# A change to a kernel

A Trainium2 kernel in raw Bass. Each change is traced through the code before it is run; then its result is given, and at the end why.

## The inputs

From the reference program:

~~~python
D_MODEL = 1024
BATCH = 1
SEQ = 256
DEPTH = 2
GRID_W = 64
N_MIXERS = 4
GROUP_WIDTH = D_MODEL // N_MIXERS
HEAD_DIM = 64
Q_BLOCK = 128
EPS = 1e-6
NA_HEADS = GROUP_WIDTH // HEAD_DIM
NA_WIN_ROWS = 8
NA_WIN_COLS = 16
DIFF_HEADS = GROUP_WIDTH // HEAD_DIM
DIFF_QK_DIM = HEAD_DIM // 2
DIFF_V_DIM = HEAD_DIM
GQA_HEADS = GROUP_WIDTH // HEAD_DIM
GQA_KV_HEADS = GQA_HEADS // 2
ROPE_THETA = 10000.0
MLA_HEADS = GROUP_WIDTH // HEAD_DIM
MLA_Q_LORA = GROUP_WIDTH
MLA_KV_LORA = GROUP_WIDTH // 2
MLA_NOPE_DIM = HEAD_DIM
MLA_ROPE_DIM = HEAD_DIM // 2
MLA_V_DIM = HEAD_DIM
D_FF = -(-8 * D_MODEL // (3 * 256)) * 256
IN_SIZES = (
    NA_HEADS * HEAD_DIM, NA_HEADS * HEAD_DIM, NA_HEADS * HEAD_DIM,
    DIFF_HEADS * 2 * DIFF_QK_DIM, DIFF_HEADS * 2 * DIFF_QK_DIM, DIFF_HEADS * DIFF_V_DIM,
    GQA_HEADS * HEAD_DIM, GQA_KV_HEADS * HEAD_DIM, GQA_KV_HEADS * HEAD_DIM,
    MLA_Q_LORA, MLA_KV_LORA, MLA_ROPE_DIM,
)
IN_WIDTH = sum(IN_SIZES)
DEPTH_2 = 4
def setup_inputs(seed=0):
    out = dict(first_inputs(seed))
    for name, value in second_inputs(seed + 1).items():
        if name != "x":
            out[name + "_2"] = value
    return out
def setup_inputs(seed=0):
    import zlib
    import numpy as np
    out = dict(_drawn_inputs(seed))
    spreads = {}
    factors = {'diff_lambda_q2': 3.355,
     'gqa_q_norm': 6.953,
     'gqa_k_norm': 6.639,
     'mla_q_norm': 5.989,
     'mla_kv_norm': 3.4,
     'nsa_q_norm_2': 8.0,
     'nsa_k_norm_2': 8.0,
     'conv_dw_b_2': 6.227,
     'conv_ln_g_2': 4.341,
     'conv_ln_b_2': 8.0,
     'moba_q_norm_2': 8.0,
     'moba_k_norm_2': 8.0}
    for name, (base, spread) in spreads.items():
        noise = np.random.default_rng([zlib.crc32(name.encode()), seed]).standard_normal(out[name].shape)
        drawn = base * np.exp(spread * noise) if base else spread * noise
        out[name] = __import__('jax').numpy.asarray(drawn.astype(out[name].dtype))
    for name, factor in factors.items():
        out[name] = (out[name] * factor).astype(out[name].dtype)
    return out
~~~

## The kernel

This version passes the check below. Parts that the changes do not touch are left out, as marked.

~~~python
import math
from contextlib import ExitStack
import numpy as np
import concourse.bass as bass
from concourse import mybir
F32 = mybir.dt.float32
F32R = mybir.dt.float32r
I32 = mybir.dt.int32
ALU = mybir.AluOpType
ACT = mybir.ActivationFunctionType
AX_X = mybir.AxisListType.X
P = 128
S, D = 256, 1024
TT = S // P
KT = D // P
# ... lines 16 to 19 left out
PK = 4
SLOTS = 4
GRID = 64
NA_H = DF_H = GQ_H = ML_H = 4
HD = 64
# ... lines 25 to 31 left out
CH_B = 512
NSA_IN = 2584
CMP_L, CMP_STRIDE, N_CMP, GROUPS = 32, 16, 15, 2
# ... lines 35 to 44 stand in the diff
QUAD = 32
LAGS = 8
PADDED = S + TAPS + 2
SHIFTED = S + 4 * (LAGS - 1)
LAYERS = [("A", 0), ("A", 1), ("nsa", 0), ("sb", 1), ("conv", 2), ("moba", 3)]
def rope_tables(pos, width):
# ... lines 51 to 57 left out
def constant_tables():
# ... lines 59 to 61 left out
    row, col = t // GRID, t % GRID
# ... lines 63 to 77 left out
    end = np.arange(N_CMP) * CMP_STRIDE + CMP_L - 1
    second = {
        "causal": tiles(np.where(t[None, :] <= t[:, None], 0.0, NEG))[:, np.r_[0:P, S:2 * S]],
        "before": tiles(np.where(t[:, None] < t[None, :], 0.0, NEG))[:, np.r_[0:S, S + P:2 * S]],
# ... lines 82 to 89 left out
    at, where = 0, {}
# ... lines 91 to 96 left out
        self.index, self.slot, self.parts = index, slot, parts
        self.floats = sum(kt * n for _, kt, n, _ in parts)
        self.before = -1
        self.landed = 0
# ... lines 101 to 108 left out
    def add(self, parts, ring=SLOTS):
        p = Piece(len(self.pieces), (len(self.pieces) - self.ring_start) % ring, parts)
        p.before = self.holder.get(p.slot, -1)
        self.slot_count[p.slot] = self.slot_count.get(p.slot, 0) + 16 * len(parts)
        p.landed = self.slot_count[p.slot]
# ... lines 114 to 121 left out
        self.chunks, self.out, self.gain, self.layer, self.post = chunks, out, gain, layer, post
        self.order = None
# ... lines 124 to 126 left out
        self.before = None
        self.row, self.l, self.uq, self.ukv, self.cmp = row, l, uq, ukv, cmp
        self.variant, self.first, self.n, self.per, self.ups, self.downs, self.kt = variant, first, n, per, ups, downs, kt
def add_gemm(plan, w, k_rows, width, out, order=None, between=None):
    chunks = []
    kt_all = k_rows // P
    for n0 in (range(0, width, W) if order is None else [W * c for c in order]):
        n = min(W, width - n0)
        pieces = []
        for k0 in range(0, kt_all, PK):
            kt = min(PK, kt_all - k0)
# ... lines 138 to 151 left out
def make_plan(A):
# ... lines 153 to 163 left out
    for index, (kind, l) in enumerate(LAYERS):
        if kind == "A":
            norm(8 * l, index, ("post_mix_norm", l))
            latent = []
            def up_projections():
                latent.append(plan.add([(0, 2, 384, ("rows", A["mla_w_uq"][l], 0, 0))]))
                latent.append(plan.add([(0, 1, 512, ("rows", A["mla_w_ukv"][l], 0, 0))]))
            g1 = add_gemm(plan, A["w_in"][l], D, A_IN, "proj", (4, 3, 2, 1, 0), {2: up_projections})
# ... lines 172 to 185 stand in the diff
            first = len(plan.pieces)
            n = FF_A // CH_A
            gu, down = A["ffn_w_gate_up"][l], A["ffn_w_down"][l]
# ... lines 189 to 200 left out
                                        "act_hi": n, "act_lo": n, "tile_done": 2, "y_sq": 2 * TT, "x_written": 2 * TT}))
        else:
            width = {"nsa": NSA_IN, "sb": 3 * D, "conv": 2 * D, "moba": 3 * D}[kind]
# ... lines 204 to 285 left out
        yield i, list(range(2, ph.n - 1))
    yield None, [ph.n - 1]
SEMS = ["x_landed", "const_landed", "second_landed", "vec_landed", "vec_later_landed", "row_landed", "na_landed", "post_landed",
# ... lines 289 to 295 stand in the diff
    plan, phases = make_plan(A)
    with ExitStack() as ctx:
        def sb(name, shape, dt=F32):
            return ctx.enter_context(nc.sbuf_tensor(name, shape, dt))
        def ps(name, shape):
            return ctx.enter_context(nc.psum_tensor(name, shape, F32))
        sem = {name: ctx.enter_context(nc.semaphore(name)) for name in SEMS}
# ... lines 303 to 309 left out
        hT_hi = sb("hT_hi", [P, KT, S], F32R)
        hT_lo = sb("hT_lo", [P, KT, S], F32R)
        proj = sb("proj", [P, TT, 3 * D])
        tiles = sb("tiles", [P, 20, S])
        prob = sb("prob", [P, 4, TT, S])
        probT = sb("probT", [P, 2, TT * S])
# ... lines 316 to 331 left out
        subln = first_rows[:, 12 * HD:14 * HD].rearrange("p (l c) -> p l c", l=2)
        lam_rows = first_rows[:, 14 * HD:18 * HD].rearrange("p (l c) -> p l c", l=2)
        small = sb("small", [P, 224])
        norm_rstd = small[:, 184:186]
        newton = small[:, 152:184]
        ss = small[:, 2:34]
        rstd = small[:, 34:66]
        mx = small[:, 66:74]
        nmx = small[:, 74:82]
        den = small[:, 82:90]
        rec = small[:, 90:98]
        lam = small[:, 98:104]
# ... lines 344 to 349 stand in the diff
        def norm_bank(j):
            return (tr, up)[j // 2][:, j % 2, :]
        def sum_bank(ph, i, t):
            if ph.out in ("proj", "gated"):
                return acc[:, 2 * (i % 2) + t, :]
# ... lines 355 to 357 left out
        accT = acc[:, :, :].rearrange("p b (k s) -> p (b k) s", k=2)
# ... lines 359 to 367 left out
        ident = cb("ident")
# ... lines 369 to 388 left out
        def f32(ap):
            return ap.bitcast(F32)
        def col(name):
            return A_COLS[name]
        def bc(ap, shape):
            return ap.broadcast_to(shape)
# ... lines 395 to 399 left out
        for l in range(2):
            heads = gq_gain[:, l, :].rearrange("p (h c) -> p h c", c=HD)
# ... lines 402 to 417 left out
        def unit(q, k, outs, bias=None, scale=1.0, gate=None, pair=None, causal=False):
            return dict(q=q, k=k, outs=outs, bias=bias, scale=scale, gate=gate, pair=pair,
                        causal=causal)
        def score_columns(u, qt):
            return slice(P if u["causal"] and qt == 0 else S * qt, S * qt + S)
# ... lines 423 to 430 stand in the diff
        def half_rows(tile, row, rows):
            return tiles[row:row + rows, tile, :]
        def pair_steps():
            steps = []
            def pair(heads, bias=None, scale=1.0, diff=None):
                for qt in range(TT):
# ... lines 437 to 451 stand in the diff
                           HD * (t if u == 0 else 1 - t), 4 + u) for u in range(2)])
            for t in range(2):
# ... lines 454 to 459 stand in the diff
            return (up[:, :, 0:S], acc[:, 2:4, 0:S])[i % 2]
        NSA_ORDER = (0, 2, 4, 6, 1, 3, 5, 7)
        def c_share(hh):
            g = hh // 4
            return c_value[0:N_CMP, HD2 * g:HD2 * g + HD2], c_probT[:, hh // 4, hh % 4, :]
        def units_nsa():
            us = []
            for hh in NSA_ORDER:
                g = hh // 4
                for b in range(2):
# ... lines 470 to 472 left out
                    us.append(unit(tiles[:, hh, :], tiles[:, (10, 12)[b] + g, :], outs, bias=c2("causal"), causal=True,
                                   scale=float(HD2) ** -0.5, gate=gates[:, :, 8 * (b + 1) + hh], pair=(("open", "inner") if hh % 2 == 0 else ("open", "close"))[b]))
            return us
        def units_moba():
# ... lines 477 to 481 left out
            return [unit(tiles[:, hh, :], tiles[:, H2 + hh, :], outs(hh), bias=c2("causal"), causal=True,
                         scale=float(HD2) ** -0.5, pair="halves") for hh in range(H2)]
        x_tap = h[:, 0, 0:CMP_L * GROUPS * N_CMP]
# ... lines 485 to 546 left out
        def jobs_for(kind):
            def two(c, w=P, step=P):
                return [proj[:, t, c + step * i:c + step * i + w] for i in range(2) for t in range(TT)]
            if kind == "A":
                one = [proj[:, t, col("gq_k"):col("gq_k") + P] for t in range(TT)]
                ks = [[kcat[:, t, 2 * j + i, :] for i in range(2) for t in range(TT)] for j in range(2)]
                return [(two(col("df_q")), tiles[:, 4:6, :], 1.0), (two(col("df_k")), tiles[:, 6:8, :], 1.0),
                        (two(col("gq_q")), tiles[:, 8:10, :], -float(HD) ** -0.5), (one, tiles[:, 10:11, :], 1.0),
                        (two(2048, 96, 96), tiles[0:96, 11:13, :], -96.0 ** -0.5),
                        (two(2048 + 192, 96, 96), tiles[0:96, 13:15, :], -96.0 ** -0.5),
                        (ks[0], tiles[0:96, 15:17, :], 1.0), (ks[1], tiles[0:96, 17:19, :], 1.0),
                        (two(col("na_q")), tiles[:, 0:2, :], 1.0), (two(col("na_k")), tiles[:, 2:4, :], 1.0)]
            qs = [(two(2 * P * j), tiles[:, 2 * j:2 * j + 2, :], 1.0) for j in range(4)]
            if kind == "nsa":
                return qs + [(two(c), tiles[:, 8 + 2 * j:10 + 2 * j, :], 1.0)
                             for j, c in enumerate((1024, 1536, 2048, 1280))]
            if kind == "sb":
                qs = [(src, dst, float(HD2) ** -0.5) for src, dst, _ in qs]
            return qs + [(two(D + 2 * P * j), tiles[:, H2 + 2 * j:H2 + 2 * j + 2, :], 1.0) for j in range(4)]
# ... lines 566 to 649 left out
            def link(ins):
                done[0] += 1
                ins.then_inc(sem["pool_step"], 1)
                pool.wait_ge(sem["pool_step"], done[0])
# ... lines 654 to 718 left out
                pool.wait_ge(sem["pt_evac"], n["pt_evac"] + 2)
# ... lines 720 to 723 left out
                pool.wait_ge(sem["pt_evac"], n["pt_evac"] + 3)
# ... lines 725 to 757 left out
                            pool.wait_ge(sem["act_lo"], along(i, steps, lambda c: n["act_lo"] + 2 * c))
# ... lines 759 to 762 left out
                                .then_inc(sem["r2_ready"], 1)
                n.advance(ph)
        @block.scalar
        def _(act):
# ... lines 767 to 769 left out
            def link(ins):
                steps_done[0] += 1
                ins.then_inc(sem["act_step"], 1)
                act.wait_ge(sem["act_step"], steps_done[0])
# ... lines 774 to 788 left out
                        act.wait_ge(sem["hT_tr"], n["hT_tr"] + k // 2 + 1)
                    g = gain_col[:, ph.gain + k:ph.gain + k + 1]
                    nc.scalar.activation(hT_hi[:, k, :], norm_bank(k // 2)[:, S * (k % 2):S * (k % 2) + S], ACT.Copy,
                                         scale=g).then_inc(sem["hT_hi"], 1)
# ... lines 793 to 822 left out
                            act.wait_ge(sem["pt_ready"], n["pt_ready"] + 1)
# ... lines 824 to 826 left out
                            ins.then_inc(sem["pt_evac"], 1)
# ... lines 828 to 838 left out
                act.wait_ge(sem["pt_ready"], base + j + 1)
                nc.scalar.activation(padded_rows(j), pairs(tr[:, j % 2, :]), ACT.Copy).then_inc(sem["pt_evac"], 1)
# ... lines 841 to 865 left out
            def evac_job(j, dst, scale, base):
                act.wait_ge(sem["pt_ready"], base + j + 1)
                src = tr[0:dst.shape[0], j % 2, 0:dst.shape[1] * S].rearrange("p (a s) -> p a s", s=S)
                nc.scalar.activation(dst, src, ACT.Copy, scale=scale).then_inc(sem["pt_evac"], 1)
# ... lines 870 to 884 left out
                act.wait_ge(sem["pt_ready"], n["pt_ready"] + jj + 1)
# ... lines 886 to 890 left out
                act.wait_ge(sem["x_tap"], n["x_tap"] + 2 - b)
                nc.scalar.activation(aux_hi[:, 0:960], x_tap, ACT.Copy).then_inc(sem["aux_hi"], 1)
            def cmp_out(ph, b):
                act.wait_ge(sem["cmp_tr"], n["cmp_tr"] + 2 - b)
                nc.scalar.activation((c_keyT, c_valueT)[b], up[:, b, HD2:HD2 + 30], ACT.Copy)\
                    .then_inc(sem["cmp_evac"], 1)
            def cmp_raw(ph, b):
                act.wait_ge(sem["piece_used"], ph.cmp[b][1] + 1)
                nc.scalar.activation(c_raw[b], up[0:30, b, 0:HD2], ACT.Copy).then_inc(sem["cmp_raw"], 1)
# ... lines 900 to 940 left out
                    nc.scalar.activation(kcat[:, t, :, 0:HD], kv[:, :, 0:HD], ACT.Copy).then_inc(sem["kcat_a"], 1)
                act.wait_ge(sem["lam_ready"], n["lam_ready"] + 1)
                nc.scalar.activation(lam[:, 0:2], lam[:, 2:4], ACT.Exp).then_inc(sem["lam_exp"], 1)
# ... lines 944 to 956 left out
            def unit_pipeline(us, jobs, extra={}):
                with_T = [i for i, u in enumerate(us) if u["pair"] != 0]
                for i in range(len(us) + 3):
                    if i < len(us):
# ... lines 961 to 963 left out
                        for qt in range(TT):
# ... lines 965 to 967 left out
                            nc.scalar.activation(dst, src, ACT.Exp, bias=nmx[:, c:c + 1],
                                                 scale=u["scale"], accum_out=den[:, c:c + 1]).then_inc(sem["p_exp"], 1)
                    if i >= 2 and (i - 2) in with_T:
                        j = with_T.index(i - 2)
                        act.wait_ge(sem["pt_ready"], n["pt_ready"] + jobs + j + 1)
                        if j >= 2:
                            act.wait_ge(sem["o_done"], n["o_done"] + j - 1)
                        width = S + P if us[i - 2]["causal"] else TT * S
                        nc.scalar.activation(probT[:, j % 2, 0:width], tr[:, (jobs + j) % 2, 0:width], ACT.Copy)\
                            .then_inc(sem["pt_evac"], 1)
                    if i in extra:
                        extra[i]()
            def mix_out_hi(ks, n_o):
                act.wait_ge(sem["o_done"], n["o_done"] + n_o)
                for k in ks:
                    nc.scalar.activation(hT_hi[:, k, :], accT[:, k, :], ACT.Copy).then_inc(sem["hT_hi"], 1)
            def pair_exp(step, i):
                slot = i % 4
                act.wait_ge(sem["s_max"], n["s_max"] + i + 1)
                for u in range(2):
# ... lines 988 to 1029 stand in the diff
                nc.scalar.activation(gates, proj[:, :, 2560:2584], ACT.Sigmoid).then_inc(sem["gate_ready"], 1)
                cmp_out(ph, 0)
                act.wait_ge(sem["pt_ready"], n["pt_ready"] + 7)
                nc.scalar.activation(c_value[0:N_CMP, :], tr[0:N_CMP, 0, 0:2 * HD2], ACT.Copy)\
                    .then_inc(sem["pt_evac"], 1)
                nsa_job(7, 5)
                nsa_job(8, 6)
                def c_exp():
                    act.wait_ge(sem["c_sub"], n["c_sub"] + 1)
                    nc.scalar.activation(c_score, c_score, ACT.Exp, scale=float(HD2) ** -0.5).then_inc(sem["c_exp"], 1)
# ... lines 1040 to 1096 left out
                        nc.scalar.activation(hT_hi[:, k - 1, :], silu[:, k - 1, :], ACT.Copy).then_inc(sem["hT_hi"], 1)
# ... lines 1098 to 1126 left out
                        act.wait_ge(sem["g_ready"], along(i, steps, lambda c: n["g_ready"] + c + 1))
# ... lines 1128 to 1135 left out
                        act.wait_ge(sem["r2_ready"], along(i, steps, lambda c: n["r2_ready"] + jobs * c + j + 1))
                        src = (ffn_product if ph.variant == "A" else ffn_r2)[:, W * j:W * j + W]
                        nc.scalar.activation((last_hi if final else aux_hi)[:, W * j:W * j + W], src, ACT.Copy)\
                            .then_inc(sem["act_hi"], 1)
# ... lines 1140 to 1164 left out
        def _(dve):
# ... lines 1166 to 1168 left out
            def link(ins):
                done[0] += 1
                ins.then_inc(sem["dve_step"], 1)
                dve.wait_ge(sem["dve_step"], done[0])
            def mark(ins):
                done[0] += 1
                ins.then_inc(sem["dve_step"], 1)
# ... lines 1176 to 1202 left out
                    dve.wait_ge(sem["hT_hi"], n["hT_hi"] + 2 * (k // 2) + 2)
# ... lines 1204 to 1206 left out
                        in1=f32(hT_hi[:, k, :]), op0=ALU.mult, op1=ALU.subtract).then_inc(sem["hT_lo"], 1)
# ... lines 1208 to 1287 left out
                        nc.vector.tensor_scalar(nmx[:, c], mx[:, c], -u["scale"], None, ALU.mult)\
# ... lines 1289 to 1292 left out
                        dve.wait_ge(sem["p_exp"], n["p_exp"] + 2 * i)
# ... lines 1294 to 1305 left out
                                                               op0=ALU.mult, op1=ALU.add).then_inc(sem["p_norm"], 1)
                            else:
                                nc.vector.tensor_scalar(pq, pq, r, None, ALU.mult).then_inc(sem["p_norm"], 1)
# ... lines 1309 to 1312 left out
                    dve.wait_ge(sem["hT_hi"], n["hT_hi"] + 2 * (k // 2) + 2)
                    nc.vector.tensor_tensor(hT_lo[:, k, :], accT[:, k, :], f32(hT_hi[:, k, :]), ALU.subtract)\
                        .then_inc(sem["hT_lo"], 1)
# ... lines 1316 to 1318 left out
            def A_0(ph):
# ... lines 1320 to 1328 left out
                ins.then_inc(sem["prep"], 1)
            def A_1(ph):
# ... lines 1331 to 1334 left out
                root(rstd[:, 0:12], ss[:, 0:12], HD).then_inc(sem["gq_root"], 1)
                for k in range(3):
                    dve.wait_ge(sem["aux_hi"], n["aux_hi"] + (2 if k < 2 else 3))
                    g = 96 + 2 * ph.l + k if k < 2 else 100 + ph.l
                    nc.vector.scalar_tensor_tensor(
                        out=aux_lo[:, S * k:S * k + S], in0=tr[:, k // 2, S * (k % 2):S * (k % 2) + S],
                        scalar=gain_col[:, g:g + 1], in1=f32(aux_hi[:, S * k:S * k + S]), op0=ALU.mult,
                        op1=ALU.subtract).then_inc(sem["aux_lo"], 1)
            def A_2(ph):
# ... lines 1344 to 1347 left out
                nc.vector.tensor_copy(proj[:, 1, A_IN:A_IN + W], tr[:, 1, :]).then_inc(sem["lat_d"], 1)
            def A_3(ph):
# ... lines 1350 to 1352 left out
                nc.vector.tensor_reduce(lam[:, 2:4], pr, AX_X, ALU.add).then_inc(sem["lam_ready"], 1)
# ... lines 1354 to 1360 left out
            def steps_early(l):
                dve.wait_ge(sem["lam_exp"], n["lam_exp"] + 1)
                link(nc.vector.tensor_tensor(lam[:, 5:6], lam[:, 1:2], lam[:, 0:1], ALU.subtract))
                link(nc.vector.tensor_scalar(lam[:, 4:5], lam[:, 5:6], -(0.8 - 0.6 * math.exp(-0.3 * l)), None, ALU.add))
                dve.wait_ge(sem["na_ready"], n["na_ready"] + NA_H)
# ... lines 1366 to 1373 stand in the diff
                if step["bias"] is None:
                    nc.vector.tensor_reduce(nmx[:, 2 * slot:2 * slot + 2], pair_banks(i), AX_X, ALU.min)\
                        .then_inc(sem["s_max"], 1)
                else:
                    for u in range(2):
                        ins = nc.vector.tensor_tensor_reduce(
# ... lines 1380 to 1439 stand in the diff
                    dve.wait_ge(sem["heads_sq"], n["heads_sq"] + TT * s + t + 1)
                    sq = head_sq[t][:, 0:heads * HD2].rearrange("p (h c) -> p h c", c=HD2)
                    link(nc.vector.tensor_reduce(ss[:, cols[t]:cols[t] + heads], sq, AX_X, ALU.add))
                a, b = cols[0], cols[1] + heads
                root(rstd[:, a:b], ss[:, a:b], HD2).then_inc(sem["heads_root"], 1)
            def heads_rope(kind, s, t):
                views, heads, cols, gain = head_set(kind, s)
# ... lines 1447 to 1461 left out
                for a in (0, 64):
                    ins = nc.vector.tensor_tensor(part(tmp, a), part(v, 64 - a), table(128 + a, 192 + a), ALU.mult)
# ... lines 1464 to 1466 left out
            def cmp_taps(b):
                t0 = (8, 14)[b]
                dve.wait_ge(sem["pt_evac"], n["pt_evac"] + 2 - b)
# ... lines 1470 to 1474 left out
                nc.vector.tensor_tensor(dst, src, pos, ALU.add).then_inc(sem["x_tap"], 1)
            def cmp_lo(b):
                dve.wait_ge(sem["x_tap"], n["x_tap"] + 2 - b)
# ... lines 1478 to 1510 left out
                dve.wait_ge(sem["c_ready"], n["c_ready"] + 1)
# ... lines 1512 to 1517 left out
                    .then_inc(sem["c_sub"], 1)
                dve.wait_ge(sem["gate_ready"], n["gate_ready"] + 1)
# ... lines 1520 to 1537 left out
                    nc.vector.tensor_tensor(sb_logit[i], up[:, i % 2, 0:SEEN], c2("before"), ALU.add)\
# ... lines 1539 to 1555 left out
                dve.wait_ge(sem["pt_evac"], n["pt_evac"] + 4)
# ... lines 1557 to 1583 left out
                    dve.wait_ge(sem["hT_hi"], n["hT_hi"] + k + 1)
                    nc.vector.tensor_tensor(hT_lo[:, k, :], silu[:, k, :], f32(hT_hi[:, k, :]), ALU.subtract)\
                        .then_inc(sem["hT_lo"], 1)
# ... lines 1587 to 1612 left out
                            dve.wait_ge(sem["rows_done"], n["rows_done"] + 1)
                            nc.vector.tensor_copy(rstd_rows, rows_bank).then_inc(sem["rows_taken"], 1)
                            dve.wait_ge(sem["rows_taken"], n["rows_taken"] + 1)
                        dve.wait_ge(sem["piece_used"], along(i, steps, used))
                        if steps[0] > 0:
                            dve.wait_ge(sem["r2_ready"], along(i, steps, lambda c: n["r2_ready"] + c))
                            dve.wait_ge(sem["act_lo"], along(i, steps, lambda c: n["act_lo"] + c))
# ... lines 1620 to 1622 left out
                            .then_inc(sem["g_ready"], 1)
                        nc.vector.tensor_tensor(pairs(up_scaled), sums[1], factors, ALU.mult)\
                            .then_inc(sem["u_ready"], 1)
                        if steps[0] > 0:
                            next_piece(0)
                        dve.wait_ge(sem["u_ready"], along(i, steps, lambda c: n["u_ready"] + c + 1))
                        dve.wait_ge(sem["r_ready"], along(i, steps, lambda c: n["r_ready"] + c + 1))
                        nc.vector.tensor_tensor(ffn_product, gate_silu, up_scaled, ALU.mult).then_inc(sem["r2_ready"], 1)
# ... lines 1631 to 1633 left out
                        dve.wait_ge(sem["act_hi"], along(i, steps, lambda c: n["act_hi"] + jobs * c + j + 1))
# ... lines 1635 to 1637 left out
                                                ALU.subtract).then_inc(sem["act_lo"], 1)
# ... lines 1639 to 1667 left out
        def _(pe):
# ... lines 1669 to 1775 left out
            def job(j, src, base):
                if j >= 2:
                    pe.wait_ge(sem["pt_evac"], base + j - 1)
                for b, ap in enumerate(src):
                    last = nc.tensor.transpose(tr[0:ap.shape[1], j % 2, P * b:P * b + P], ap, ident)
                last.then_inc(sem["pt_ready"], 1)
# ... lines 1782 to 1853 left out
            def unit_pipeline(us, jobs, extra={}):
                with_T = [i for i, u in enumerate(us) if u["pair"] != 0]
                for i in range(len(us) + 3):
# ... lines 1857 to 1867 left out
                    if i >= 2 and (i - 2) in with_T:
                        j = with_T.index(i - 2)
                        pe.wait_ge(sem["p_norm"], n["p_norm"] + 2 * (j + 1))
                        if jobs + j >= 2:
                            pe.wait_ge(sem["pt_evac"], n["pt_evac"] + jobs + j - 1)
# ... lines 1873 to 1882 left out
                        last.then_inc(sem["pt_ready"], 1)
                    if i >= 3 and (i - 3) in with_T:
                        j = with_T.index(i - 3)
                        u = us[i - 3]
                        pe.wait_ge(sem["pt_evac"], n["pt_evac"] + jobs + j + 1)
# ... lines 1888 to 1903 left out
                        last.then_inc(sem["o_done"], 1)
                    if i in extra:
                        extra[i]()
            def mix_A(ph):
                def late_jobs():
                    pe.wait_ge(sem["evac_a"], n["evac_a"])
                    pe.wait_ge(sem["evac_d"], n["evac_d"])
# ... lines 1911 to 1922 stand in the diff
                    if i < len(steps):
                        step = steps[i]
                        if steps[i - 2]["bias"] is not None:
                            pe.wait_ge(sem["s_max"], n["s_max"] + i - 1)
# ... lines 1927 to 1966 stand in the diff
                for jj in range(2, 6):
                    job(jj, jobs[jj - 2][0], n["pt_evac"])
                cmp_turn(0)
                pe.wait_ge(sem["cmp_evac"], n["cmp_evac"] + 2)
                pe.wait_ge(sem["pt_evac"], n["pt_evac"] + 5)
# ... lines 1972 to 1974 left out
                last.then_inc(sem["pt_ready"], 1)
                pe.wait_ge(sem["evac_a"], n["evac_a"])
                pe.wait_ge(sem["evac_d"], n["evac_d"])
                pe.wait_ge(sem["pt_evac"], n["pt_evac"] + 6)
# ... lines 1979 to 1984 left out
                last.then_inc(sem["c_ready"], 1)
# ... lines 1986 to 1988 left out
                pe.wait_ge(sem["pt_evac"], n["pt_evac"] + 9)
# ... lines 1990 to 2155 left out
def kernel(**inputs):
# ... lines 2157 to 2163 left out
    for name, a in given.items():
        arrays["in_" + name] = a
        A[name] = nc.dram_tensor("in_" + name, list(a.shape), mybir.dt.from_np(a.dtype), kind="ExternalInput").ap()
# ... lines 2167 to 2171 left out
~~~

## The check

Each version is built for the chip and then run in the instruction-level simulator with its race detector on. The run must end, and the outputs must be finite and agree with the reference within bounds. A version can fail by a data race, a semaphore race, a deadlock, NaN or inf, wrong values, a read of memory that it has not written, or a refusal by the build. The simulator fills memory that was never written with NaN and refuses most reads of bytes that still belong to an earlier tile.

## Change 1, to the kernel above

~~~diff
--- before.py
+++ after.py
@@ -35,10 +35,9 @@
 TAPS = 31
 CONV_PE = 6
 PAIR_STEPS = 20
-STEP_ORDER = (4, 12, 5, 13, 6, 7, 14, 8, 9, 15, 10, 11, 0, 1, 2, 3, 16, 17, 18, 19)
+STEP_ORDER = (4, 5, 6, 7, 8, 9, 10, 11, 12, 13, 14, 15, 0, 1, 2, 3, 16, 17, 18, 19)
 TURN_LAG = 3
-NA_LAST, DF_LAST, GQ_LAST = (max(STEP_ORDER.index(i) for i in range(a, b)) for a, b in ((0, 4), (4, 12), (12, 16)))
-NA_FIRST, ML_FIRST = (min(STEP_ORDER.index(i) for i in range(a, a + 4)) for a in (0, 16))
+DIFF_TURN = 13
 STEPS_EARLY = 2
 JOBS_EARLY, JOBS_A = 8, 10
 EARLY = 4
@@ -172,14 +171,15 @@
             phases.append(g1)
             uq, ukv = latent
             c = mix_counts(units(PAIR_STEPS, PAIR_STEPS, 10))
+            c.update({"pt_evac": 10 + PAIR_STEPS // 2, "pt_evac_d": PAIR_STEPS // 2, "p_norm": 0, "o_taken": 5, "diff_sq": 1})
             c.update({"prep": 1, "lat_sq": 4, "gq_root": 1, "gq_prep": 1, "ml_prep": 1, "lat_a": 2, "lat_d": 2,
                       "na_flip": 1, "na_ready": NA_H, "aux_tr": 2, "aux_hi": 3, "aux_lo": 3,
-                      "lam_ready": 1, "lam_exp": 1, "hT_tr": 1, "kcat_a": 2, "od_ready": 1, "od_taken": 2})
+                      "lam_ready": 1, "lam_exp": 1, "hT_tr": 4, "kcat_a": 2, "od_ready": 1})
             phases.append(Phase("mixA", l=l, uq=uq, ukv=ukv, counts=c))
             g1.mix = phases[-1]
             g2 = add_gemm(plan, A["w_o"][l], D, D, "y")
             g2.row = 2 * l
-            g2.order = (4, 5, 2, 3, 0, 1, 6, 7)
+            g2.order = (2, 3, 4, 5, 0, 1, 6, 7)
             phases.append(g2)
             norm(16 + 8 * l, None, ("post_ffn_norm", l))
             plan.align()
@@ -289,7 +289,7 @@
         "out_stored", "hi_ready", "lo_ready", "piece_used", "x_written", "ss_ready", "rstd_ready", "tile_done", "y_sq", "hT_tr", "hT_hi",
         "hT_lo", "evac_a", "evac_d", "s_ready", "s_max", "p_exp", "p_norm", "pt_ready", "pt_evac", "o_done",
         "prep", "lat_sq", "gq_root", "gq_prep", "ml_prep", "lat_a", "lat_d", "tab_ready", "heads_sq", "heads_root", "heads_scaled", "aux_tr", "aux_hi", "aux_lo", "na_ready", "na_flip", "lam_ready", "lam_exp", "kcat_a", "r_ready",
-        "r2_ready", "g_ready", "u_ready", "rows_done", "rows_taken", "act_hi", "act_lo", "od_ready", "od_taken", "cmp_raw", "cmp_tr", "cmp_evac", "x_tap", "gate_ready", "c_ready", "c_sub",
+        "r2_ready", "g_ready", "u_ready", "rows_done", "rows_taken", "act_hi", "act_lo", "od_ready", "od_taken", "o_taken", "diff_sq", "pt_evac_d", "cmp_raw", "cmp_tr", "cmp_evac", "x_tap", "gate_ready", "c_ready", "c_sub",
         "c_exp", "c_prob", "c_turned", "c_turn_evac", "sb_z", "sb_n", "sb_exp", "sb_log", "sb_sp", "sb_sum", "sb_diff", "sb_prob", "pad_ready", "tap_tr", "tap_evac", "quads_ready", "rows_out", "conv_used", "diag_ready", "conv_evac", "conv_done", "mean_ready", "centred", "sq_ready",
         "var_ready", "normed", "silu_ready", "dve_step", "act_step", "pool_step", "vec_tr", "vec_evac"]
 def first_second_block(nc, A, out, conv_rows, where_both, where_first, where_second):
@@ -344,6 +344,8 @@
         gates = small[:, 104:152].rearrange("p (t b) -> p t b", t=TT)
         c_max = small[:, 186:202]
         c_rec = small[:, 202:218]
+        pair_den = small[:, 186:202]
+        pair_rec = small[:, 202:218]
         acc = ps("acc", [P, 4, W])
         tr = ps("tr", [P, 2, W])
         up = ps("up", [P, 2, W])
@@ -423,8 +425,19 @@
         def scores_of(slot):
             return prob[:, slot, :, :].rearrange("p t s -> p (t s)")
         def turn_index(j):
-            return JOBS_EARLY + j if j < STEPS_EARLY else JOBS_A + j
-        O_PLACE = {0: 0, 1: 1, 2: 2, 3: 3, 4: 0, 5: 1, 6: 2, 7: 3}
+            if j < STEPS_EARLY:
+                return JOBS_EARLY + j
+            return JOBS_A + j + (j >= DIFF_TURN)
+        def by_vector(j):
+            return j % 2 == 1
+        def evacs(index):
+            by_a, by_d = min(index + 1, JOBS_EARLY), 0
+            if index >= JOBS_EARLY + STEPS_EARLY:
+                by_a += min(index - JOBS_EARLY - STEPS_EARLY + 1, JOBS_A - JOBS_EARLY)
+            for j in range(PAIR_STEPS):
+                if turn_index(j) <= index:
+                    by_a, by_d = by_a + (not by_vector(j)), by_d + by_vector(j)
+            return by_a, by_d
         def causal_outs(dst, v_col):
             v = [proj[:, kt, v_col:v_col + HD2] for kt in range(TT)]
             return [(dst, v[0], ("columns", 0, S)), (dst[:, P:S], v[1], ("columns", S, S + P))]
@@ -437,15 +450,15 @@
                     steps.append(dict(qt=qt, heads=heads, bias=bias and [b[:, S * qt:S * qt + S] for b in bias],
                                       scale=scale, diff=diff))
             def head(q, k, v_col, row, k_tile):
-                return dict(q=q, k=k, v=[proj[:, kt, v_col:v_col + HD] for kt in range(TT)],
-                            out=accT[row:row + HD, O_PLACE[k_tile], :])
+                return dict(q=q, k=k, v=[proj[:, kt, v_col:v_col + HD] for kt in range(TT)], place=2 * (k_tile % 2) + row // HD)
             for t in range(2):
                 pair([head(half_rows(t, HD * u, HD), half_rows(2 + t, HD * u, HD), col("na_v") + HD * (2 * t + u), HD * u, t)
                       for u in range(2)], bias=[na_bias[:, 2 * t + u, :] for u in range(2)], scale=float(HD) ** -0.5)
             for hh in range(DF_H):
                 t, row = hh // 2, 64 * (hh % 2)
                 pair([dict(q=half_rows(4 + t, row + 32 * m, 32), k=half_rows(6 + t, row + 32 * m, 32),
-                           v=[proj[:, kt, col("df_v") + HD * hh:col("df_v") + HD * hh + HD] for kt in range(TT)])
+                           v=[proj[:, kt, col("df_v") + HD * hh:col("df_v") + HD * hh + HD] for kt in range(TT)],
+                           place=2 * m + hh % 2)
                       for m in range(2)], bias=[c1("dist")] * 2, scale=df_slope(hh), diff=hh)
             for t in range(2):
                 pair([head(half_rows(8 + t, HD * u, HD), half_rows(10, HD * u, HD), col("gq_v") + HD * u,
@@ -454,6 +467,18 @@
                 pair([head(tiles[0:96, 11 + 2 * t + u, :], tiles[0:96, 15 + 2 * t + u, :],
                            A_IN + 128 * (2 * t + u) + 64, HD * u, 6 + t) for u in range(2)])
             return [steps[i] for i in STEP_ORDER]
+        def den_at(i, u):
+            step = pair_steps()[i]
+            at = 8 * (i // 4 % 2) + 4 * step["qt"] + step["heads"][u]["place"]
+            return pair_den[:, at:at + 1]
+        def group_bank(g):
+            return acc[:, g % 2, :].rearrange("p (t a c) -> p t a c", t=TT, c=HD)
+        def group_cols(g):
+            at = 256 * (1, 1, 2, 0, 3)[g]
+            return h[:, :, at:at + 256]
+        def group_tiles(g):
+            at = 2 * (1, 1, 2, 0, 3)[g]
+            return slice(at, at + 2)
         def pair_bank(i, u):
             return (up[:, u, 0:S], acc[:, 2 + u, 0:S])[i % 2]
         def pair_banks(i):
@@ -988,42 +1013,37 @@
                     c, dst = 2 * slot + u, prob[:, slot, u, :]
                     src = dst if step["bias"] is not None else pair_bank(i, u)
                     nc.scalar.activation(dst, src, ACT.Exp, bias=nmx[:, c:c + 1], scale=-1.0,
-                                         accum_out=den[:, c:c + 1]).then_inc(sem["p_exp"], 1)
+                                         accum_out=den_at(i, u)).then_inc(sem["p_exp"], 1)
             def mix_A(ph):
-                def pair_out_hi(ks):
-                    for k in ks:
-                        nc.scalar.activation(hT_hi[:, k, :], accT[:, O_PLACE[k], :], ACT.Copy).then_inc(sem["hT_hi"], 1)
+                def out_hi(g, bank, turned):
+                    act.wait_ge(sem["hT_tr"], n["hT_tr"] + turned)
+                    nc.scalar.activation(hT_hi[:, group_tiles(g), :], bank.rearrange("p (k s) -> p k s", k=2), ACT.Copy)\
+                        .then_inc(sem["hT_hi"], 2)
                 steps = pair_steps()
                 for i in range(STEPS_EARLY, len(steps) + TURN_LAG + 1):
                     if i < len(steps):
                         pair_exp(steps[i], i)
-                    if 0 <= i - TURN_LAG < len(steps):
-                        j = i - TURN_LAG
-                        width = S if steps[j]["diff"] is not None else 2 * S
-                        act.wait_ge(sem["pt_ready"], n["pt_ready"] + turn_index(j) + 1)
+                    j = i - TURN_LAG
+                    if 0 <= j < len(steps) and not by_vector(j):
+                        act.wait_ge(sem["pt_ready"], n["pt_ready"] + turn_index(j) + 1 - (j >= DIFF_TURN))
                         if j >= 2:
                             act.wait_ge(sem["o_done"], n["o_done"] + j - 1)
-                        nc.scalar.activation(probT[:, j % 2, 0:width], tr[:, j % 2, 0:width], ACT.Copy)\
+                        nc.scalar.activation(probT[:, j % 2, :], tr[:, turn_index(j) % 2, :], ACT.Copy)\
                             .then_inc(sem["pt_evac"], 1)
                     if i == STEPS_EARLY + TURN_LAG - 1:
-                        for j in range(JOBS_EARLY, JOBS_A):
-                            _, dst, scale = jobs_for("A")[j]
-                            evac_job(j + STEPS_EARLY, dst, scale, n["pt_ready"])
-                    if i == GQ_LAST + 5:
-                        act.wait_ge(sem["o_done"], n["o_done"] + GQ_LAST + 1)
-                        pair_out_hi((4, 5))
-                    if i == DF_LAST + 5:
-                        act.wait_ge(sem["o_done"], n["o_done"] + DF_LAST + 1)
-                        nc.scalar.activation(h[:, 0, 0:512], acc[:, 1, :], ACT.Copy).then_inc(sem["od_taken"], 1)
-                        nc.scalar.activation(h[:, 0, 512:1024], acc[:, 1, :], ACT.Square).then_inc(sem["od_taken"], 1)
-                    if i == DF_LAST + 8:
-                        act.wait_ge(sem["hT_tr"], n["hT_tr"] + 1)
-                        pair_out_hi((2, 3))
-                    if i == NA_LAST + 6:
-                        act.wait_ge(sem["o_done"], n["o_done"] + NA_LAST + 1)
-                        pair_out_hi((0, 1))
-                act.wait_ge(sem["o_done"], n["o_done"] + PAIR_STEPS)
-                pair_out_hi((6, 7))
+                        for k in range(JOBS_EARLY, JOBS_A):
+                            _, dst, scale = jobs_for("A")[k]
+                            evac_job(k + STEPS_EARLY, dst, scale, n["pt_ready"])
+                    if i == 12:
+                        act.wait_ge(sem["o_taken"], n["o_taken"] + 2)
+                        nc.scalar.activation(group_cols(4), group_cols(1), ACT.Square).then_inc(sem["diff_sq"], 1)
+                    if i == 15:
+                        out_hi(1, tr[:, (turn_index(DIFF_TURN) - 1) % 2, :], 1)
+                    if i == 17:
+                        out_hi(2, acc[:, 0, :], 2)
+                    if i == 21:
+                        out_hi(3, acc[:, 1, :], 3)
+                out_hi(4, acc[:, 0, :], 4)
             def mix_nsa(ph):
                 for jj in range(2, 6):
                     nsa_job(jj, jj - 2)
@@ -1366,8 +1386,6 @@
                 steps = pair_steps()
                 for i in range(STEPS_EARLY):
                     pair_max(steps[i], i)
-                    if i:
-                        pair_scaled(steps[i - 1], i - 1)
             def pair_max(step, i):
                 slot = i % 4
                 dve.wait_ge(sem["s_ready"], n["s_ready"] + i + 1)
@@ -1380,60 +1398,70 @@
                             prob[:, slot, u, :], pair_bank(i, u), step["bias"][u], -step["scale"], -LOWEST, ALU.add,
                             ALU.min, nmx[:, 2 * slot + u:2 * slot + u + 1])
                     ins.then_inc(sem["s_max"], 1)
-            def pair_scaled(step, i):
-                slot = i % 4
-                c = slice(2 * slot, 2 * slot + 2)
-                dve.wait_ge(sem["p_exp"], n["p_exp"] + 2 * (i + 1))
-                link(nc.vector.reciprocal(rec[:, c], den[:, c]))
-                p0, p1 = prob[:, slot, 0, :], prob[:, slot, 1, :]
-                r0, r1 = (rec[:, 2 * slot + u:2 * slot + u + 1] for u in range(2))
-                if step["diff"] is not None:
-                    mark(nc.vector.tensor_scalar(r1, r1, lam[:, 4:5], None, ALU.mult))
-                    link(nc.vector.tensor_scalar(p0, p0, r0, None, ALU.mult))
-                    nc.vector.scalar_tensor_tensor(out=p1, in0=p1, scalar=r1, in1=p0, op0=ALU.mult, op1=ALU.add)\
-                        .then_inc(sem["p_norm"], 2)
-                else:
-                    nc.vector.tensor_scalar(p0, p0, r0, None, ALU.mult).then_inc(sem["p_norm"], 1)
-                    nc.vector.tensor_scalar(p1, p1, r1, None, ALU.mult).then_inc(sem["p_norm"], 1)
             def mix_A(ph):
                 l = ph.l
-                od = h[:, 0, 0:512].rearrange("p (a c) -> p a c", c=HD)
-                def diff_sums():
-                    dve.wait_ge(sem["od_taken"], n["od_taken"] + 2)
-                    sq = h[:, 0, 512:1024].rearrange("p (a c) -> p a c", c=HD)
-                    link(nc.vector.tensor_reduce(ss[:, 16:24], sq, AX_X, ALU.add))
+                steps = pair_steps()
+                def group_rec(g):
+                    dve.wait_ge(sem["p_exp"], n["p_exp"] + 8 * (g + 1))
+                    rec = pair_rec[:, 8 * (g % 2):8 * (g % 2) + 8]
+                    link(nc.vector.reciprocal(rec, pair_den[:, 8 * (g % 2):8 * (g % 2) + 8]))
+                    if g < 2:
+                        r1 = rec.rearrange("p (t a) -> p t a", t=TT)[:, :, 2:4]
+                        link(nc.vector.tensor_scalar(r1, r1, lam[:, 4:5], None, ALU.mult))
+                def group_out(g):
+                    dve.wait_ge(sem["o_done"], n["o_done"] + 4 * (g + 1))
+                    rec = pair_rec[:, 8 * (g % 2):8 * (g % 2) + 8].rearrange("p (t a) -> p t a", t=TT)
+                    rec = bc(rec.unsqueeze(3), [P, TT, 4, HD])
+                    dst = group_cols(4 if g < 2 else g)
+                    ins = nc.vector.tensor_tensor(dst.rearrange("p t (a c) -> p t a c", c=HD), group_bank(g), rec, ALU.mult)
+                    if g < 2:
+                        link(ins)
+                        ins = nc.vector.tensor_tensor(group_cols(1)[:, :, 128 * g:128 * g + 128], dst[:, :, 0:128],
+                                                      dst[:, :, 128:256], ALU.add)
+                    ins.then_inc(sem["o_taken"], 1)
                 def diff_root():
+                    dve.wait_ge(sem["diff_sq"], n["diff_sq"] + 1)
+                    sums = ss[:, 16:24].rearrange("p (t a) -> p t a", t=TT)
+                    link(nc.vector.tensor_reduce(sums, group_cols(4).rearrange("p t (a c) -> p t a c", c=HD), AX_X, ALU.add))
                     link(root(rstd[:, 16:24], ss[:, 16:24], HD))
                 def diff_gain():
-                    link(nc.vector.tensor_tensor(od, od, bc(rstd[:, 16:24].unsqueeze(2), [P, 8, HD]), ALU.mult))
+                    od = group_cols(1).rearrange("p t (a c) -> p t a c", c=HD)
+                    r = rstd[:, 16:24].rearrange("p (t a) -> p t a", t=TT)
+                    link(nc.vector.tensor_tensor(od, od, bc(r.unsqueeze(3), [P, TT, 4, HD]), ALU.mult))
                     keep = 1.0 - (0.8 - 0.6 * math.exp(-0.3 * l))
-                    nc.vector.scalar_tensor_tensor(out=od, in0=od, scalar=keep,
-                                                   in1=bc(subln[:, l, :].unsqueeze(1), [P, 8, HD]), op0=ALU.mult,
+                    gain = bc(subln[:, l, :].unsqueeze(1).unsqueeze(1), [P, TT, 4, HD])
+                    nc.vector.scalar_tensor_tensor(out=od, in0=od, scalar=keep, in1=gain, op0=ALU.mult,
                                                    op1=ALU.mult).then_inc(sem["od_ready"], 1)
-                def pair_out_lo(ks, landed):
+                def out_lo(g, bank, landed):
                     dve.wait_ge(sem["hT_hi"], n["hT_hi"] + landed)
-                    for k in ks:
-                        nc.vector.tensor_tensor(hT_lo[:, k, :], accT[:, O_PLACE[k], :], f32(hT_hi[:, k, :]), ALU.subtract)\
-                            .then_inc(sem["hT_lo"], 1)
-                steps = pair_steps()
+                    k = group_tiles(g)
+                    nc.vector.tensor_tensor(hT_lo[:, k, :], bank.rearrange("p (k s) -> p k s", k=2), f32(hT_hi[:, k, :]),
+                                            ALU.subtract).then_inc(sem["hT_lo"], 2)
                 for i in range(STEPS_EARLY, len(steps) + TURN_LAG + 1):
                     if i < len(steps):
                         pair_max(steps[i], i)
-                    if i <= len(steps):
-                        pair_scaled(steps[i - 1], i - 1)
-                    if i == GQ_LAST + 6:
-                        pair_out_lo((4, 5), 2)
-                    if i == DF_LAST + 5:
-                        diff_sums()
-                    if i == DF_LAST + 6:
+                    j = i - TURN_LAG
+                    if 0 <= j < len(steps) and by_vector(j):
+                        dve.wait_ge(sem["pt_ready"], n["pt_ready"] + turn_index(j) + 1 - (j >= DIFF_TURN))
+                        if j >= 2:
+                            dve.wait_ge(sem["o_done"], n["o_done"] + j - 1)
+                        nc.vector.tensor_copy(probT[:, j % 2, :], tr[:, turn_index(j) % 2, :]).then_inc(sem["pt_evac_d"], 1)
+                    if i in (4, 8, 12, 16, 20):
+                        group_rec(i // 4 - 1)
+                    if i in (8, 12, 16, 20):
+                        group_out(i // 4 - 2)
+                    if i == 13:
                         diff_root()
-                    if i == DF_LAST + 7:
+                    if i == 14:
                         diff_gain()
-                    if i == DF_LAST + 8:
-                        pair_out_lo((2, 3), 4)
-                    if i == NA_LAST + 7:
-                        pair_out_lo((0, 1), 6)
-                pair_out_lo((6, 7), 8)
+                    if i == 16:
+                        out_lo(1, tr[:, (turn_index(DIFF_TURN) - 1) % 2, :], 2)
+                    if i == 18:
+                        out_lo(2, acc[:, 0, :], 4)
+                    if i == 22:
+                        out_lo(3, acc[:, 1, :], 6)
+                group_out(4)
+                out_lo(4, acc[:, 0, :], 8)
             def heads_root(kind, s):
                 views, heads, cols, _ = head_set(kind, s)
                 for t in range(TT):
@@ -1911,12 +1939,18 @@
                     for j in range(JOBS_EARLY, JOBS_A):
                         keep_clock(acc[:, 0, 0:S], 3)
                         job(j + STEPS_EARLY, jobs_for("A")[j][0], n["pt_evac"])
-                def diff_turn():
-                    pe.wait_ge(sem["od_ready"], n["od_ready"] + 1)
+                def turn_free(index):
+                    by_a, by_d = evacs(index - 2)
+                    pe.wait_ge(sem["pt_evac"], n["pt_evac"] + by_a)
+                    if by_d:
+                        pe.wait_ge(sem["pt_evac_d"], n["pt_evac_d"] + by_d)
+                    if index == turn_index(DIFF_TURN) + 1:
+                        pe.wait_ge(sem["hT_lo"], n["hT_lo"] + 2)
+                def out_turn(g, bank):
+                    at = group_cols(g)
                     for k in range(2):
                         for t in range(TT):
-                            last = nc.tensor.transpose(accT[:, O_PLACE[2 + k], P * t:P * t + P],
-                                                       h[:, 0, 256 * t + P * k:256 * t + P * k + P], ident)
+                            last = nc.tensor.transpose(bank[:, S * k + P * t:S * k + P * t + P], at[:, t, P * k:P * k + P], ident)
                     last.then_inc(sem["hT_tr"], 1)
                 steps = pair_steps()
                 for i in range(STEPS_EARLY, len(steps) + TURN_LAG + 1):
@@ -1927,40 +1961,50 @@
                         else:
                             pe.wait_ge(sem["p_exp"], n["p_exp"] + 2 * (i - 1))
                         pair_scores(step, i)
-                    if 0 <= i - TURN_LAG < len(steps):
-                        j = i - TURN_LAG
-                        pe.wait_ge(sem["pt_evac"], n["pt_evac"] + turn_index(j) - 1)
-                        both_heads = steps[j]["diff"] is None
-                        for u in ((0, 1) if both_heads else (1,)):
-                            pe.wait_ge(sem["p_norm"], n["p_norm"] + 2 * j + u + 1)
+                    j = i - TURN_LAG
+                    if 0 <= j < len(steps):
+                        turn_free(turn_index(j))
+                        for u in range(2):
+                            pe.wait_ge(sem["p_exp"], n["p_exp"] + 2 * j + u + 1)
                             for kt in range(TT):
-                                at = P * (TT * u + kt) if both_heads else P * kt
-                                last = nc.tensor.transpose(tr[:, j % 2, at:at + P],
+                                at = P * (TT * u + kt)
+                                last = nc.tensor.transpose(tr[:, turn_index(j) % 2, at:at + P],
                                                            prob[:, j % 4, u, P * kt:P * kt + P], ident)
                         last.then_inc(sem["pt_ready"], 1)
                     if i == STEPS_EARLY + TURN_LAG - 1:
                         late_jobs()
-                    if i == DF_LAST + 8:
-                        diff_turn()
+                    if i == 15:
+                        turn_free(turn_index(DIFF_TURN) - 1)
+                        pe.wait_ge(sem["od_ready"], n["od_ready"] + 1)
+                        out_turn(1, tr[:, (turn_index(DIFF_TURN) - 1) % 2, :])
+                    if i == 17:
+                        pe.wait_ge(sem["o_taken"], n["o_taken"] + 3)
+                        out_turn(2, acc[:, 0, :])
+                    if i == 21:
+                        pe.wait_ge(sem["o_taken"], n["o_taken"] + 4)
+                        out_turn(3, acc[:, 1, :])
                     if i > TURN_LAG:
                         j = i - TURN_LAG - 1
                         step = steps[j]
-                        pe.wait_ge(sem["pt_evac"], n["pt_evac"] + turn_index(j) + 1)
-                        if j == NA_FIRST:
-                            pe.wait_ge(sem["hT_lo"], n["hT_lo"] + 2)
-                        if j == ML_FIRST:
+                        by_a, by_d = evacs(turn_index(j))
+                        if by_vector(j):
+                            pe.wait_ge(sem["pt_evac_d"], n["pt_evac_d"] + by_d)
+                        else:
+                            pe.wait_ge(sem["pt_evac"], n["pt_evac"] + by_a)
+                        if j in (8, 12):
+                            pe.wait_ge(sem["o_taken"], n["o_taken"] + j // 4 - 1)
+                        if j == 16:
                             pe.wait_ge(sem["hT_lo"], n["hT_lo"] + 4)
-                        for kt in range(TT):
-                            if step["diff"] is not None:
-                                at = 256 * step["qt"] + HD * step["diff"]
-                                last = nc.tensor.matmul(acc[:, 1, at:at + HD], probT[:, j % 2, P * kt:P * kt + P],
-                                                        step["heads"][0]["v"][kt], start=kt == 0, stop=kt == TT - 1)
-                                continue
-                            for u in range(2):
-                                head, at = step["heads"][u], P * (TT * u + kt)
-                                last = nc.tensor.matmul(head["out"][:, P * step["qt"]:P * step["qt"] + P], head["v"][kt],
-                                                        probT[:, j % 2, at:at + P], start=kt == 0, stop=kt == TT - 1)
+                        for u in range(2):
+                            head = step["heads"][u]
+                            at = 256 * step["qt"] + HD * head["place"]
+                            for kt in range(TT):
+                                last = nc.tensor.matmul(acc[:, j // 4 % 2, at:at + HD],
+                                                        probT[:, j % 2, P * (TT * u + kt):P * (TT * u + kt) + P],
+                                                        head["v"][kt], start=kt == 0, stop=kt == TT - 1)
                         last.then_inc(sem["o_done"], 1)
+                pe.wait_ge(sem["o_taken"], n["o_taken"] + 5)
+                out_turn(4, acc[:, 0, :])
             def mix_nsa(ph):
                 jobs = jobs_for("nsa")
                 pe.wait_ge(sem["prep"], n["prep"] + 4)
~~~

### Trace

1. The hunks in order, without judgement.
 - Constants: `STEP_ORDER` becomes 4..15, 0..3, 16..19; `DIFF_TURN = 13`; the `*_LAST` and `*_FIRST` names go.
 - Plan: new counts for `pt_evac` (20), `pt_evac_d` (10), `p_norm` (0), `o_taken` (5), `diff_sq` (1) and `hT_tr` (4); `g2.order` changes.
 - `SEMS`: three new names.
 - `small`: `pair_den` at 186:202 and `pair_rec` at 202:218.
 - Helpers: `turn_index`, `by_vector`, `evacs`, head `place`, `den_at`, `group_bank` (`acc` banks 0 and 1), `group_cols` (columns of `h`), `group_tiles`.
 - Scalar `mix_A`: even turns are evacuated here; `out_hi` and one Square are added.
 - Vector: `pair_scaled` goes; odd turns are evacuated here; `group_rec`, `group_out`, `diff_root`, `diff_gain` and `out_lo` run.
 - Tensor: `turn_free`, `out_turn`, both heads transposed unscaled, output matmuls with probabilities stationary. `late_jobs` keeps its `job(...)` calls.

2. Order and groups. Positions 0-3 are steps 4-7 (diff heads 0, 1), 4-7 are diff heads 2, 3, 8-11 are GQA, 12-15 are NA and 16-19 are MLA. `group_cols` gives column starts 256, 256, 512, 0, 768 and `group_tiles` gives 2, 2, 4, 0, 6, so they agree. For diff, `place=2*m + hh%2`, and `group_out` adds columns 0:128 to 128:256, pairing m=0 with m=1 of one head. The second map is multiplied by `lam[:, 4:5]`, which is the negated lambda. For GQA, t=0 takes places 0 and 3, and t=1 takes 1 and 2, all distinct. The mapping closes.

3. Do the new output matmuls disturb each other's written bits? Each goes to `acc[:, j // 4 % 2, at:at+HD]` with `start=kt == 0`. Both kt of one head are issued before the next head, so a later start clears only bits of finished sums. The data stays, as the Trainium skill's PSUM page says. This closes.

4. Turn indices and `pt_ready`. j=0, 1 have indices 8, 9; the late jobs have 10, 11; j=2 has 12; j=12 has 22; the diff turn has 23; j=13 has 24; j=19 has 30. The diff turn increments `hT_tr`, so the wait for j=13 is 24+1-1 = 24. The increments are 10 jobs and 14 turns, also 24. Counts hold.

5. Evacuation counts. Scalar makes 8 early, 10 even turns and 2 late jobs, 20 in all. Vector makes 10 on `pt_evac_d`. `turn_free(12)` calls `evacs(10)`: 8 early, one late and j=0 give 10 by Scalar, while j=1 gives 1 by Vector. This is right. `turn_free(8)` wants 7 and `turn_free(9)` wants 8, also right.

6. `late_jobs` runs at i = 2+3-1 = 4, right after the transposes of j=1. It calls `job(10, ...)` and `job(11, ...)`, and `job` itself is unchanged: `pe.wait_ge(sem["pt_evac"], base + j - 1)`.
 - Index 10 goes to `tr` bank 0, last held by index 8 (j=0, Scalar). The wait is for 9, namely 8 early plus j=0. It closes.
 - Index 11 goes to `tr` bank 1, last held by index 9, which is j=1. By `by_vector(1)`, Vector evacuates that turn with `nc.vector.tensor_copy(probT[:, j % 2, :], tr[:, turn_index(j) % 2, :]).then_inc(sem["pt_evac_d"], 1)`. The wait in `job(11)` is for `pt_evac` at 10.
 
 Which increment is the tenth? At its i=4 Scalar skips j=1, since it is `by_vector`, and runs `evac_job` for index 10, which makes `pt_evac` 10. The wait is thus met by evacuation of bank 0 and says nothing about the reader of bank 1.

7. Does another chain order Vector's copy of j=1 before `job(11)`?
 - Vector at i=4 runs `pair_max(4)` and then the copy, which waits for `pt_ready` at 10.
 - Scalar's `pair_exp(4)` waits for `s_max` at 5, the increment of `pair_max(4)`. That precedes the copy in Vector's program.
 - Scalar's evacuation of index 10 waits for `pt_ready` at 11, from PE's `job(10)`.
 - In `late_jobs`, PE's waits before the transposes of `job(11)` are `evac_a` and `evac_d` at phase bases, `pt_evac` at 9 and at 10. PE's score wait at i=4 is `s_max` at 3.
 
 None carries the copy's completion. The first wait on `pt_evac_d` is `turn_free(12)` at i=5, after `job(11)` has written the bank. The body of `keep_clock` is left out, but its call takes an output and a count, with no semaphore value for this turn. PE's write of `tr[:, 1, ...]` and Vector's read of `tr[:, 1, :]` are unordered. The PSUM page also makes TensorE writing a bank while VectorE reads it a collision. Late data in the bank could even reach `probT`.

8. Other bank 1 reuse. Index 23 waits through `evacs(21)`, which includes j=11 on Vector. Index 25 adds `hT_lo` at 2, which covers Scalar's and Vector's reads of the diff turn. These close.

9. Accumulator reuse. j=8 waits for `o_taken` 1 (group 0, bank 0), and j=12 for 2 (bank 1). `out_turn(2)` at i=17 waits for 3, and j=16 waits for `hT_lo` 4. `out_turn(3)` waits for 4, and `out_turn(4)` for 5. Each covers the last reader of its bank.

10. Can it deadlock? `group_out(1)` at Vector i=12 needs `o_done` 8, made by PE at i=11. Scalar's Square at 12 needs `o_taken` 2. `diff_root` at 13 needs that Square, and PE at 15 needs `od_ready` from Vector's 14. `group_out(3)` at 20 needs j=15, made at PE's i=19. No cycle is found.

11. Small buffers. `pair_den` half 0 is rewritten from exp(8). That exp waits for `s_max` 9, later on Vector than the linked `group_rec(0)`. `pair_rec` half 0 is rewritten at i=12, after `group_out(0)` read it at i=8 in a multiply that is linked. `diff_gain` reads columns summed unlinked, but `diff_sq` follows `o_taken` 2. `group_cols(4)` is rewritten by group 4 only after the Square. All close.

12. Weighing. Arithmetic, groups and the main waits hold. The one fault is at the second late job: its old count on `pt_evac` no longer includes j=1, whose evacuation moved to `pt_evac_d`. The missing order is present on every schedule and met in the first mixA phase. The forecast is a data race on `tr` bank 1 between PE's late transposes and Vector's copy.

Verdict before the run: it fails with a data race (chance of passing: 6 in 100).

### Result

The version was refused by the build.

~~~text
AssertionError: scalar_tensor_tensor: in1 lowers to [[1152, 128], [0, 2], [0, 4], [1, 64]], which has 3 free dimensions of more than one element; the compiler back end takes at most two besides the partition dimension (contiguous dimensions merge: slice or rearrange the operand so that they do, or issue one scalar_tensor_tensor per outer index) (the compiler back end: "ScalarTensorTensor instruction requires 2D or 3D inputs")
  line 1184, in first_second_block: @block.vector
  line 1691, in _: todo[ph.kind](ph)
  line 1456, in mix_A: diff_gain()
  line 1433, in diff_gain: nc.vector.scalar_tensor_tensor(out=od, in0=od, scalar=keep, in1=gain, op0=ALU.mult,
~~~

## Trying a fix

The build refuses `diff_gain`'s `scalar_tensor_tensor`: `in1` is `[[1152, 128], [0, 2], [0, 4], [1, 64]]`, a partition dimension and three free ones, of 2, 4 and 64 elements, where two are allowed. The change set this off by giving `gain` the shape `[P, TT, 4, HD]`; the old `[P, 8, HD]` had two. One instruction per `t` leaves `[P, 4, HD]`. Only the last raises `od_ready`, planned at 1, as `pair_max` does with its two writes. No other printed `scalar_tensor_tensor` has this shape.

The refusal hid the fault of steps 6 and 7: `job(11)` needs Vector's first `pt_evac_d` before rewriting `tr` bank 1. `turn_free` in `late_jobs` supplies that wait; changing `job` would touch other mixers.

~~~diff
--- before.py
+++ after.py
@@ -1430,7 +1430,9 @@
                     link(nc.vector.tensor_tensor(od, od, bc(r.unsqueeze(3), [P, TT, 4, HD]), ALU.mult))
                     keep = 1.0 - (0.8 - 0.6 * math.exp(-0.3 * l))
-                    gain = bc(subln[:, l, :].unsqueeze(1).unsqueeze(1), [P, TT, 4, HD])
-                    nc.vector.scalar_tensor_tensor(out=od, in0=od, scalar=keep, in1=gain, op0=ALU.mult,
-                                                   op1=ALU.mult).then_inc(sem["od_ready"], 1)
+                    gain = bc(subln[:, l, :].unsqueeze(1), [P, 4, HD])
+                    for t in range(TT):
+                        ins = nc.vector.scalar_tensor_tensor(out=od[:, t, :, :], in0=od[:, t, :, :], scalar=keep, in1=gain,
+                                                             op0=ALU.mult, op1=ALU.mult)
+                    ins.then_inc(sem["od_ready"], 1)
                 def out_lo(g, bank, landed):
                     dve.wait_ge(sem["hT_hi"], n["hT_hi"] + landed)
@@ -1939,4 +1941,5 @@
                     for j in range(JOBS_EARLY, JOBS_A):
                         keep_clock(acc[:, 0, 0:S], 3)
+                        turn_free(j + STEPS_EARLY)
                         job(j + STEPS_EARLY, jobs_for("A")[j][0], n["pt_evac"])
                 def turn_free(index):
~~~

Each gain operand now has two free dimensions, and `od_ready` still rises once. `turn_free(10)` asks for `pt_evac` 9; `turn_free(11)` asks for 9 and `pt_evac_d` 1, which Vector reaches at i=4 from `pt_ready` 10 without needing the late jobs, so no cycle arises. The remaining risk is a left-out user of `h` or `acc`, since the new groups use both halves of `h`, or a later refusal hidden so far. Passing is likelier than not. Chance of passing: 68 in 100.

The patched version passed the check.

The run confirms that the refusal is gone and the check passes; the patched version was not run on a chip. The patch cures the fault and keeps the change. No run tested the `turn_free` hunk alone, so the race it closes stays reasoned from the code. `job(11)` still waits for `pt_evac` at 10, the evacuation of index 10 from bank 0, which bank 1 does not need.

## Why change 1 failed

The rule comes from the build: each input of a `scalar_tensor_tensor` may keep two free dimensions after contiguous ones merge. `od` meets it, because its four heads of 64 columns form one run and only the `t` step stays apart. Before the change, the eight blocks of 64 columns, four heads for each of the two values of `qt`, lay in one row of 512 columns, so a single stride-0 dimension of 8 carried the gain.

On a chip. The build refuses this version, so no program exists and nothing reaches a chip.

The trace in hindsight. No step checked operand shapes. Step 11 touched `diff_gain` only for the order of its reads and closed with "All close". The printed diff showed the warning: the removed line broadcast the gain to `[P, 8, HD]`, the new one to `[P, TT, 4, HD]` for the same instruction. The added dimension was visible before the run; the limit, and that the two stride-0 loops stay separate, are known only from the message.

Steps 6 and 7 reasoned soundly from the printed lines, and the patched version adds the wait that they found missing. The version with that race was refused before any simulation, so no run showed it. Step 12 erred in calling it "the one fault" and in forecasting a data race, since a build refusal comes before any simulation.

To carry over. When a change regroups a tensor so that a `scalar_tensor_tensor` input gains a dimension, count the free dimensions of more than one element in each input after contiguous ones merge, with each stride-0 broadcast counted as a dimension of its own, before tracing semaphores; more than two besides the partition dimension is refused.
